# A change to a kernel

A Trainium2 kernel in Tile. Each change is traced through the code before it is run; then its result is given, and at the end why.

## The inputs

From the reference program:

~~~python
D_MODEL = 1024
BATCH = 1
SEQ = 512
DEPTH = 1
DEC_BATCH = 8
DEC_SEQ = 4
PAST_LEN = 2048
PAGE_SIZE = 128
MIX_W = D_MODEL
ATT_W = MIX_W // 2
HG_W = MIX_W - ATT_W
ATT_DH = 64
ATT_H = ATT_W // ATT_DH
DIL_PATTERNS = ((128, 1), (512, 4), (2048, 16))
MAX_WINDOW = 2048
Q_BLOCK = 128
HG_DK = 128
HG_H = HG_W // HG_DK
HG_DV = HG_W // HG_H
HG_CHUNK = 64
N_MEM = 256
X_H = 4
X_DH = 128
X_W = X_H * X_DH
D_FF = 2816
CONV_W = 3
EPS = 1e-6
IN_COLS = 3 * ATT_W + 4 * HG_W
IN_SPLITS = (ATT_W, 2 * ATT_W, 3 * ATT_W, 3 * ATT_W + HG_W, 3 * ATT_W + 2 * HG_W, 3 * ATT_W + 3 * HG_W)
kernel_name = 'hymba_hgrn2_dilated_decoder_step'
_drawn_inputs = setup_inputs
def setup_inputs(seed: int = 0) -> dict:
    key = jax.random.key(seed)
    ks = iter(jax.random.split(key, 40))
    nrm = lambda shape, scale=1.0: jax.random.normal(next(ks), shape, jnp.float32) * scale
    gain = lambda shape: 1.0 + 0.02 * jax.random.normal(next(ks), shape, jnp.float32)
    win_buf = min(MAX_WINDOW, PAST_LEN)
    return {
        'x_prompt': nrm((BATCH, SEQ, D_MODEL)),
        'x_sample': nrm((DEC_BATCH, DEC_SEQ, D_MODEL)),
        'cache_win_k': nrm((DEPTH, DEC_BATCH, win_buf, ATT_H, ATT_DH)),
        'cache_win_v': nrm((DEPTH, DEC_BATCH, win_buf, ATT_H, ATT_DH)),
        'state_hgrn': nrm((DEPTH, DEC_BATCH, HG_H, HG_DK, HG_DV), 0.1),
        'state_ffn_conv': nrm((DEPTH, DEC_BATCH, CONV_W - 1, D_FF)),
        'cache_mem_k': nrm((DEPTH, DEC_BATCH, N_MEM, X_H, X_DH)),
        'cache_mem_v': nrm((DEPTH, DEC_BATCH, N_MEM, X_H, X_DH)),
        'mem_prompt': nrm((BATCH, N_MEM, D_MODEL)),
        'hg_lb_logits': nrm((DEPTH + 1, HG_W)),
        'norm_mix': gain((DEPTH, D_MODEL)),
        'w_in': nrm((DEPTH, D_MODEL, IN_COLS), D_MODEL ** -0.5),
        'att_out_norm': gain((DEPTH, ATT_W)),
        'hg_out_norm': gain((DEPTH, HG_W)),
        'w_out': nrm((DEPTH, MIX_W, D_MODEL), MIX_W ** -0.5),
        'norm_cross': gain((DEPTH, D_MODEL)),
        'norm_mem': gain((DEPTH, D_MODEL)),
        'w_cq': nrm((DEPTH, D_MODEL, X_W), D_MODEL ** -0.5),
        'w_ck': nrm((DEPTH, D_MODEL, X_W), D_MODEL ** -0.5),
        'w_cv': nrm((DEPTH, D_MODEL, X_W), D_MODEL ** -0.5),
        'w_co': nrm((DEPTH, X_W, D_MODEL), X_W ** -0.5),
        'norm_ffn': gain((DEPTH, D_MODEL)),
        'w_gate': nrm((DEPTH, D_MODEL, D_FF), D_MODEL ** -0.5),
        'w_up': nrm((DEPTH, D_MODEL, D_FF), D_MODEL ** -0.5),
        'conv_w': nrm((DEPTH, CONV_W, D_FF), CONV_W ** -0.5),
        'conv_b': nrm((DEPTH, D_FF), 0.01),
        'w_down': nrm((DEPTH, D_FF, D_MODEL), D_FF ** -0.5),
        'norm_final': gain((D_MODEL,)),
    }
def setup_inputs(seed=0):
    import zlib
    import numpy as np
    out = dict(_drawn_inputs(seed))
    spreads = {}
    factors = {'att_out_norm': 4.812,
     'hg_out_norm': 8.0,
     'norm_cross': 8.0,
     'norm_mem': 2.866,
     'norm_ffn': 7.433,
     'conv_b': 34.638,
     'norm_final': 30.057}
    for name, (base, spread) in spreads.items():
        noise = np.random.default_rng([zlib.crc32(name.encode()), seed]).standard_normal(out[name].shape)
        drawn = base * np.exp(spread * noise) if base else spread * noise
        out[name] = __import__('jax').numpy.asarray(drawn.astype(out[name].dtype))
    for name, factor in factors.items():
        out[name] = (out[name] * factor).astype(out[name].dtype)
    return out
~~~

## The kernel

This version passes the check below. Parts that the changes do not touch are left out, as marked.

~~~python
import math
from contextlib import ExitStack
import numpy as np
import concourse.bass as bass
import concourse.tile as tile
from concourse import mybir
from concourse._compat import with_exitstack
F32 = mybir.dt.float32
F32R = mybir.dt.float32r
AF = mybir.ActivationFunctionType
ALU = mybir.AluOpType
AX = mybir.AxisListType
D = 1024
SEQ = 512
NB = 8
TS = 4
NS = NB * TS
N = SEQ + NS
KT = D // 128
PAST = 2048
NMEM = 256
DFF = 2816
FT = DFF // 128
EPS = 1e-6
NH = 8
XH = 4
# ... lines 27 to 31 left out
LEVELS = (1, 2, 4, 8, 16, 32, 64)
FW = 564
NA = 59
ROWS = [16 * i + j for i in range(96) for j in range(TS)] + list(range(1536, 2048))
NR = len(ROWS)
# ... lines 37 to 43 stand in the diff
NCK = NR // 128
VEC_COLS = {}
CST_COLS = {}
def _span(table, name, n):
    at = sum(b - a for a, b in table.values())
    table[name] = (at, at + n)
for _n, _c in (("norm_mix", KT), ("norm_cross", KT), ("norm_mem", KT), ("norm_ffn", KT), ("norm_final", KT),
               ("att_out_norm", 4), ("hg_out_norm", 4), ("lb0", 4), ("lb1", 4), ("conv_w0", FT), ("conv_w1", FT),
               ("conv_w2", FT), ("conv_b", FT)):
# ... lines 53 to 59 stand in the diff
def _counts(d):
    d = np.asarray(d)
    return (((d >= 0) & (d <= 128)).astype(np.int64) + ((d >= 0) & (d <= 512) & (d % 4 == 0))
# ... lines 63 to 66 left out
def _constants():
    c = np.zeros((128, NCST), np.float32)
    def put(name, a):
        lo, hi = CST_COLS[name]
        c[:a.shape[0], lo:hi] = a.reshape(a.shape[0], hi - lo)
# ... lines 72 to 81 left out
    rows = np.array(ROWS)
# ... lines 83 to 99 left out
    put("mask_b", np.stack([level(w) for w in (0, 1, 2)], 1).astype(np.float32))
    put("mask_s", np.stack([level(w) for w in (0, 1, 2)], 1).astype(np.float32))
    put("batch", ((p[:32, None] // TS) == np.arange(NB)[None, :]).astype(np.float32))
    put("h8", (h[:, None] == np.arange(8)[None, :]).astype(np.float32))
# ... lines 104 to 109 stand in the diff
    def __init__(self):
        self.live = []
    def add(self, gen):
        self.live.append(gen)
        return gen
    def pump(self):
        for g in list(self.live):
            if next(g, self) is self:
                self.live.remove(g)
    def drain(self, *gens):
        while any(g in self.live for g in gens):
            self.pump()
@with_exitstack
def tile_decoder_step(ctx: ExitStack, tc: tile.TileContext, xT, memT, kwT, vw, s0, conv_in, mkT, mv, vecs, cst,
# ... lines 124 to 126 left out
    one = ctx.enter_context(tc.tile_pool(name="one", bufs=1))
    act = ctx.enter_context(tc.tile_pool(name="act", bufs=1))
    wgt = ctx.enter_context(tc.tile_pool(name="wgt", bufs=1))
    strm_ctx = ExitStack()
# ... lines 131 to 138 stand in the diff
        return one.tile([128, n], F32, tag=f"small{n}", name=name, bufs=16)
    def PD(name):
        return psum.tile([128, 512], F32, tag="dense", name=name, bufs=2)
    def PX(name):
        return psum.tile([128, 512], F32, tag="aux", name=name, bufs=5)
    def PDEC(name):
        return psum.tile([128, 512], F32, tag="dec", name=name, bufs=1)
    sides = Sides()
    evacs, pending = [], []
    def flush():
        while evacs:
            evacs.pop(0)()
        while pending:
            pending.pop(0)()
    def step():
        flush()
        sides.pump()
# ... lines 156 to 160 left out
    def V(name, i=0):
        return vec[:, VEC_COLS[name][0] + i:VEC_COLS[name][0] + i + 1]
    def C(name):
        return cs[:, CST_COLS[name][0]:CST_COLS[name][1]]
    specs = [w_in[p] for p in range(4)]
    for what, i in MIX_ORDER:
# ... lines 167 to 173 stand in the diff
                specs += [w_up[j], w_gate[j]]
        else:
            specs += [w_down[m][:, 128 * k0:128 * k1] for m in range(KT)]
    class Weights:
        def __init__(self):
            self.raw, self.hl, self.i = {}, {}, 0
        def load(self, i):
            if i < len(specs) and i not in self.raw:
                src = specs[i]
                if len(src.shape) == 2:
                    src = src.rearrange("p (k c) -> p k c", c=128)
# ... lines 185 to 187 left out
                if src.shape[2] != 128:
                    dst = dst.rearrange("p k c -> p (k c)").rearrange("p (k c) -> p k c", c=src.shape[2])
                nc.sync.dma_start(dst, src)
                self.raw[i] = (t, k)
# ... lines 192 to 202 stand in the diff
            return self.hl[self.i]
        def advance(self):
            self.load(self.i + 1)
            self.load(self.i + 2)
            self.load(self.i + 3)
            self.split(self.i + 1)
            self.i += 1
    ws = Weights()
# ... lines 211 to 231 left out
    class Stream:
        def __init__(self):
            self.tiles, self.i, self.n = [], 0, 0
        def load(self):
            if self.n < len(streams):
                src, w = streams[self.n]
                t = strm.tile([128, 4, 256], F32, tag="st", name=f"st{self.n}", bufs=AHEAD)
# ... lines 239 to 241 left out
        def take(self):
            t = self.tiles[self.i]
            self.i += 1
# ... lines 245 to 275 stand in the diff
        nc.vector.scalar_tensor_tensor(lo, src, g, hi.bitcast(F32), op0=ALU.mult, op1=ALU.subtract)
        return hi, lo
    def split_into(hl, src, g, c0, c1):
        hi, lo = (t[:, c0:c1] for t in hl)
        nc.scalar.activation(hi, src, AF.Copy, scale=g)
        nc.vector.scalar_tensor_tensor(lo, src, g, hi.bitcast(F32), op0=ALU.mult, op1=ALU.subtract)
    def split_plain(src, name):
        hi, lo = R(f"{name}h"), R(f"{name}l")
# ... lines 284 to 293 stand in the diff
            nc.scalar.activation(r[:, n0:n0 + m], ps[:, :m], AF.Ln, bias=eps, scale=1.0 / width)
            nc.scalar.activation(r[:, n0:n0 + m], r[:, n0:n0 + m], AF.Exp, scale=-0.5)
    def at_once(gen):
        for _ in gen:
            pass
# ... lines 299 to 314 stand in the diff
    for i in range(KT):
        nc.sync.dma_start(xin[i][:, :N], xT[128 * i:128 * i + 128, :])
        if i == 3:
            ws.load(1)
    mid = CST_COLS["dist"][0]
    nc.sync.dma_start(cs[:, :mid], cst[:, :mid])
    ws.load(2)
    nc.sync.dma_start(cs[:, mid:], cst[:, mid:])
    for _ in range(AHEAD):
# ... lines 324 to 335 stand in the diff
            if scale is None:
                nc.vector.tensor_tensor(out[:, n0:n0 + n], ps[:, :n], r_mix[:, n0:n0 + n], op=ALU.mult)
            else:
                nc.vector.scalar_tensor_tensor(out[:, n0:n0 + n], ps[:, :n], scale, r_mix[:, n0:n0 + n],
                                               op0=ALU.mult, op1=ALU.mult)
        dense(xs, name, evac, after=(lambda: after(out)) if after else None)
        return out
    def by_token(src, name):
        ps = PX(f"pst_{name}")
        for c in range(4):
            nc.tensor.transpose(ps[:, 128 * c:128 * c + 128], src[:, 128 * c:128 * c + 128], C("ident"))
        return ps
    def by_token_s(src, name):
        ps = PX(f"pss_{name}")
        nc.tensor.matmul(ps[:NS, :128], src[:, SEQ:N], C("ident"), start=True, stop=True)
# ... lines 351 to 355 left out
    dbias = C("dbias")
    def fill_qbd(p, q):
        for hh in range(2):
            rows = slice(64 * hh, 64 * hh + 64)
# ... lines 360 to 368 stand in the diff
            s = strm.tile([128, NR + NS], F32, tag="ds", name=f"ds{g}", bufs=2)
            mx = small(f"dmx{g}", 2)
            for hf in range(2):
                ps = PDEC(f"psd{g}{hf}")
                n = HALF + (NS if hf else 0)
                for p in range(4):
                    for qu in range(2):
                        kt = stream.take()
                        for b in range(4):
                            nc.tensor.matmul(ps[32 * b:32 * b + 32, QUART * qu:QUART * qu + QUART],
                                             qbd[:, 4 * g + b, p, :], kt[:, b, :QUART], start=p == 0 and qu == 0,
                                             stop=p == 3, skip_group_check=True)
                        stream.load()
                        if hf and qu:
# ... lines 383 to 390 stand in the diff
                                               op1=ALU.max, accum_out=mx[:, hf:hf + 1])
                if hf:
                    m2 = small(f"dm2{g}")
                    nc.vector.tensor_tensor_reduce(s[:, NR:], ps[:, HALF:n], dbias[:, NR + NS * g:NR + NS * g + NS],
                                                   1.0, NEG, op0=ALU.add, op1=ALU.max, accum_out=m2)
            m1, den = small(f"dm1{g}"), small(f"dden{g}")
# ... lines 397 to 403 left out
        for g in range(2):
# ... lines 405 to 412 left out
                        nc.tensor.transpose(ps[:, 128 * c:128 * c + 128], s[:, 128 * ck:128 * ck + 128], C("ident"))
                    else:
                        nc.tensor.transpose(ps[:NS, 128 * c:128 * c + 128], s[:, NR:NR + NS], C("ident"))
# ... lines 416 to 423 left out
            po = PDEC(f"psdo{g}")
            for ck in range(NCK):
                for fh in range(2):
                    vs = stream.take()
                    for b in range(4):
                        at = 128 * (ck % 4) + 32 * b
                        nc.tensor.matmul(po[32 * b:32 * b + 32, 256 * fh:256 * fh + 256],
# ... lines 431 to 441 stand in the diff
    def own_blocks(out, ps):
        nc.vector.tensor_tensor(out[:, :512].rearrange("p (h d) -> p h d", h=8),
                                ps.rearrange("p (h d) -> p h d", h=8),
                                C("h8")[:, :, None].to_broadcast([128, 8, 64]), op=ALU.mult)
    def decode_finish(out):
        oms = []
        for g in range(2):
            po = PX(f"psdn{g}")
            for b in range(4):
                nc.tensor.matmul(po[32 * b:32 * b + 32, :], pnew[g][:, 32 * b:32 * b + 32], vnew, start=True, stop=True)
            om = A(f"domn{g}")
            own_blocks(om, po)
            oms.append(om)
        yield
        px = PX("psds")
        for g in range(2):
            for p in range(4):
                at = slice(32 * p + 16 * g, 32 * p + 16 * g + 16)
                for i, om in enumerate((om_old[g], oms[g])):
                    nc.tensor.matmul(px[:, at], om[:, 128 * p:128 * p + 128], C("sel8"), start=i == 0, stop=i == 1)
        yield
        nc.scalar.copy(attS, px[:, :128].rearrange("p (q n) -> p q n", q=4))
        flat = attS.rearrange("p q n -> p (q n)")
# ... lines 465 to 471 stand in the diff
    def prompt_attention(p, q, k, v):
        pst = by_token(v, f"v{p}")
# ... lines 474 to 479 left out
        for hh in range(2):
            nc.vector.scalar_tensor_tensor(bias[hh][:, :512], C("dist"), -(2.0 ** -(2 * p + hh + 1)), C("lnc"),
                                           op0=ALU.mult, op1=ALU.add)
        po = PX(f"psO{p}")
        S, P, T, PT = {}, {}, {}, {}
# ... lines 485 to 491 left out
        def softmax(qb):
            nk = 128 * qb + 128
            for hh in range(2):
                pt = P[qb, hh] = A(f"P{p}{qb}{hh}")
                mx, den = small(f"mx{p}{qb}{hh}"), small(f"den{p}{qb}{hh}")
# ... lines 497 to 499 left out
                nc.scalar.activation(pt[:, :nk], pt[:, :nk], AF.Exp, bias=mx, accum_out=den)
                P[qb, hh, "den"] = den
        def normalise(qb):
            nk = 128 * qb + 128
# ... lines 504 to 511 stand in the diff
                for kt in range(qb + 1):
                    sl = slice(128 * kt, 128 * kt + 128)
                    nc.tensor.transpose(T[qb, hh][:, sl], P[qb, hh][:, sl], C("ident"))
        def keep(qb):
            nk = 128 * qb + 128
# ... lines 517 to 534 left out
            yield
        att, sq, r = A(f"att{p}"), A(f"asq{p}"), A(f"ar{p}")
# ... lines 537 to 543 stand in the diff
    lbt = one.tile([128, 4, 4], F32, name="lbt")
    l0 = vec[:, VEC_COLS["lb0"][0]:VEC_COLS["lb0"][1]]
# ... lines 546 to 557 left out
    mixed = [None] * 8
    def hgrn(h, f, q, gt, held):
        sq_, sg_ = A(f"hqs{h}"), A(f"hgs{h}")
# ... lines 561 to 568 left out
        G = A(f"hG{h}")
# ... lines 570 to 584 left out
        def level_ops(w):
            n = N if w <= 2 else SEQ
            def half(t, i):
                return t[:, :n].rearrange("p (b s w) -> p b s w", s=2, w=w)[:, :, i, :]
# ... lines 589 to 597 stand in the diff
            last = half(f, 0)[:, :, w - 1:w].to_broadcast([128, nb, w])
            nc.vector.tensor_tensor(half(f, 1), half(f, 1), last, op=ALU.mult)
            return kq
        def level_products(w, kq):
# ... lines 602 to 622 left out
        kq = level_ops(1)
# ... lines 624 to 628 left out
        ats = sml[:NS, 256:352]
# ... lines 630 to 652 left out
        pst = by_token(v, f"hv{h}")
# ... lines 654 to 658 left out
        st = [A(f"hst{h}{i}", [128, 4, 128]) for i in range(2)]
# ... lines 660 to 665 left out
        vs = sml[:NS, 0:128]
# ... lines 667 to 688 left out
        S = A(f"hS{h}")
        nc.vector.tensor_copy(S[:, :128], U[:, :128])
        for c in range(1, 4):
# ... lines 692 to 703 stand in the diff
            sl = slice(128 * c, 128 * c + 128)
            nc.tensor.matmul(po[:, sl], vtok[:, sl], AT[:, c, :], start=True, stop=c == 0)
# ... lines 706 to 714 stand in the diff
            yield
            for j in range(4):
                b = 4 * i + j
                nc.vector.scalar_tensor_tensor(st[i][:, j, :], st[i][:, j, :], ftots[:, b:b + 1],
                                               pu[:, 128 * j:128 * j + 128], op0=ALU.mult, op1=ALU.add)
        yield from hgrn_norm(h, o, gt)
        for i in range(2):
            nc.sync.dma_start(ss_out[4 * i:4 * i + 4, h].rearrange("b k v -> k b v"), st[i])
    def hgrn_norm(h, o, gt):
        sq = A(f"hsq{h}")
        nc.scalar.activation(sq[:, :N], o[:, :N], AF.Square)
# ... lines 726 to 738 stand in the diff
            nc.sync.dma_start(kT_out[128 * p:128 * p + 128, :], k[:, :N])
            nc.gpsimd.tensor_copy(knew[:, p, :], k[:, SEQ:N])
        kT.append(proj_in(f"k{p}", after=after))
    def project_v(p):
        def after(v):
            nc.sync.dma_start(vT_out[128 * p:128 * p + 128, :], v[:, :N])
            prompts.append(sides.add(prompt_attention(p, qT[p], kT[p], v)))
        proj_in(f"v{p}", after=after)
    def project_hgrn(h):
        held = {}
        f = proj_in(f"hf{h}")
        q = proj_in(f"hq{h}")
        proj_in(f"hg{h}", after=lambda gt: hg.append(sides.add(hgrn(h, f, q, gt, held))))
# ... lines 752 to 757 stand in the diff
                decode = sides.add(decode_attention())
        elif what == "v":
# ... lines 760 to 790 stand in the diff
            nc.scalar.activation(dst, dst, AF.Exp, scale=-0.5)
        yield
    sides.add(at_once(mem_norm()))
    mk = [A(f"mk{i}", [128, 2, NMEM]) for i in range(2)]
    mvt = [A(f"mvt{t}") for t in range(2)]
    for h in range(XH):
        def evac(ps, n0, n, h=h):
            nc.vector.tensor_tensor(mk[h // 2][:, h % 2, :], ps[:, :NMEM], r_mem[:, :NMEM], op=ALU.mult)
            if h % 2:
                i = h // 2
                nc.sync.dma_start(mkT_out[256 * i:256 * i + 256, :].rearrange("(h p) n -> p h n", p=128), mk[i])
# ... lines 802 to 808 stand in the diff
            for t in range(2):
                tok = slice(128 * t, 128 * t + 128)
                for j, (a, b) in enumerate(((xh, hi), (xl, hi), (xh, lo))):
                    nc.tensor.matmul(pcv[t], a[:, tok], b[:, cols], start=(c == 0 and i == 0 and j == 0),
                                     stop=(c == 3 and i == 1 and j == 2))
            if i == 0:
                ws.advance()
            step()
# ... lines 817 to 824 stand in the diff
        nc.sync.dma_start(xt[:, :N], xT[128 * m:128 * m + 128, :])
        x.append(xt)
    def add_to(m):
# ... lines 828 to 842 stand in the diff
    def split_psum(h, ps, c0, c1):
        hi, lo = (t[:, c0:c1] for t in co_hl[h])
        nc.scalar.copy(hi, ps)
        nc.vector.tensor_tensor(lo, ps, hi.bitcast(F32), op=ALU.subtract)
    def softmax_exp(ps, pt, name):
        mx, den = small(f"cmx{name}", 2), small(f"cden{name}", 2)
        nc.vector.tensor_reduce(mx, ps.rearrange("p (a n) -> p a n", a=2), axis=AX.X, op=ALU.max, negate=True)
        for a in range(2):
            sl = slice(256 * a, 256 * a + 256)
            nc.scalar.activation(pt[:, sl], ps[:, sl], AF.Exp, bias=mx[:, a:a + 1], accum_out=den[:, a:a + 1])
        return den
    def softmax_scale(pt, den):
        nc.vector.reciprocal(den, den)
        for a, eng in ((0, nc.vector), (1, nc.gpsimd)):
            sl = slice(256 * a, 256 * a + 256)
            eng.tensor_scalar(pt[:, sl], pt[:, sl], den[:, a:a + 1], None, op0=ALU.mult)
    pss = PDEC("ps_cs")
    def cross_sample_scores(h):
        for g in range(2):
            kt = stream.take()
            for b in range(4):
                nc.tensor.matmul(pss[32 * b:32 * b + 32, 256 * g:256 * g + 256], cqbd[:, 4 * g + b, h, :],
                                 kt[:, b, :], start=g == 0 and h == 0, stop=h == 3, skip_group_check=True)
            stream.load()
    def cross_sample():
        spt = A("csp")
        den = softmax_exp(pss, spt, "s")
# ... lines 870 to 872 left out
        pts = []
# ... lines 874 to 900 left out
        for g in range(2):
            for h in range(XH):
                at = 32 * h + 16 * g
                nc.tensor.matmul(pcs[:, at:at + 16], oms[g][:, 128 * h:128 * h + 128], C("sel4"), start=True,
                                 stop=True)
# ... lines 906 to 970 stand in the diff
    nc.sync.dma_start(cst_in, conv_in)
    last2 = ffn.tile([128, FT, 18], F32, name="last2")
    W = 560
    ssq3 = SumSq("final")
# ... lines 975 to 979 left out
    def ffn_up(j):
# ... lines 981 to 987 left out
        def evac(ps, n0, n):
            if n0 == 0:
                nc.vector.tensor_tensor(ug[:, 2:2 + n], ps[:, :n], r_ffn[:, :n], op=ALU.mult)
            else:
                nc.vector.tensor_tensor(ug[:, 2 + n0:2 + SEQ], ps[:, :SEQ - n0], r_ffn[:, n0:SEQ], op=ALU.mult)
                nc.vector.tensor_tensor(seg(ug)[:, :, 2:6], by_batch(ps[:, SEQ - n0:n]), by_batch(r_ffn[:, SEQ:N]),
                                        op=ALU.mult)
        def conv():
# ... lines 996 to 1004 left out
            nc.gpsimd.tensor_tensor(c[:, :W], c[:, :W], sg[:, :W], op=ALU.mult)
            nc.gpsimd.tensor_tensor(up[:, :SEQ], up[:, :SEQ], c[:, :SEQ], op=ALU.mult)
# ... lines 1007 to 1015 stand in the diff
        for m in range(KT):
            dense([hid[j] for j in range(k0, k1)], f"d{k0}_{m}", add_to(m),
                  after=(lambda m=m: ssq3.add(x[m][:, :N])) if k1 == FT else None)
    for what, k0, k1 in FFN_ORDER:
        if what == "up":
            for j in range(k0, k1):
                ffn_up(j)
        else:
            ffn_down(k0, k1)
# ... lines 1025 to 1031 stand in the diff
                                       op1=ALU.mult)
        nc.sync.dma_start(yT[128 * m:128 * m + 128, :], y[:, :N])
_OUTS = [("yT", (D, N)), ("kT_out", (512, N)), ("vT_out", (512, N)), ("st_out", (HGH, 128, 128)),
# ... lines 1035 to 1095 left out
~~~

## The check

Each version is built for the chip and then run in the instruction-level simulator with its race detector on. The run must end, and the outputs must be finite and agree with the reference within bounds. A version can fail by a data race, a semaphore race, a deadlock, NaN or inf, wrong values, a read of memory that it has not written, or a refusal by the build. The simulator fills memory that was never written with NaN and refuses most reads of bytes that still belong to an earlier tile. Tile gives a tile its slot at its first write; tiles of one tag take their slots in the order in which the code first writes them, while other ready work may be reordered; a deadlock over slots is found when the kernel is built.

## Change 1, to the kernel above

~~~diff
--- before.py
+++ after.py
@@ -37,7 +37,9 @@
 HALF = NR // 2
 QUART = NR // 4
 AHEAD = 5
-BEAT = (4, 5)
+CUTS = ((0, 256), (256, 288))
+CUT_A, CUT_B = slice(0, 256), slice(256, N)
+PACE = (1, 2)
 MIX_ORDER = (("k", 0), ("k", 1), ("k", 2), ("k", 3), ("h", 0), ("v", 0), ("h", 1), ("v", 1), ("h", 2), ("h", 3),
              ("v", 2), ("v", 3))
 WO_ORDER = (4, 5, 6, 0, 1, 7, 2, 3)
@@ -53,7 +55,7 @@
     _span(VEC_COLS, _n, _c)
 for _n, _c in (("ident", 128), ("ones", 128), ("blk64", 128), ("dist", 512), ("lnc", 512), ("dbias", NR + 2 * NS),
                ("mask_a", 96), ("mask_b", 96), ("mask_s", 96), ("batch", NB), ("h8", 8), ("h4", 4), ("sel8", 16),
-               ("sel4", 16)):
+               ("sel4", 16), ("sel32", 32), ("own", 2)):
     _span(CST_COLS, _n, _c)
 NVEC = max(b for _, b in VEC_COLS.values())
 NCST = max(b for _, b in CST_COLS.values())
@@ -104,6 +106,8 @@
     put("h4", (h[:, None] == np.arange(4)[None, :]).astype(np.float32))
     bt = (p // 32) * TS + t
     put("sel8", (bt[:, None] == np.arange(16)[None, :]).astype(np.float32))
+    put("sel32", (p[:, None] % 32 == np.arange(32)[None, :]).astype(np.float32))
+    put("own", ((p[:, None] % 32) // TS == 4 * np.arange(2)[None, :] + p[:, None] // 32).astype(np.float32))
     put("sel4", ((bt[:, None] == np.arange(16)[None, :]) & (h[:, None] < 4)).astype(np.float32))
     return c
 class Sides:
@@ -131,8 +135,8 @@
     strm = strm_ctx.enter_context(tc.tile_pool(name="strm", bufs=1))
     psum = ctx.enter_context(tc.tile_pool(name="psum", bufs=1, space=bass.MemoryType.PSUM))
     ctx.enter_context(tc.manual_schedule())
-    def A(name, shape=None):
-        return act.tile(shape or [128, FW], F32, tag="a", name=name, bufs=NA)
+    def A(name, shape=None, dt=F32):
+        return act.tile(shape or [128, FW], dt, tag="a", name=name, bufs=NA)
     def R(name):
         return act.tile([128, FW], F32R, tag="a", name=name, bufs=NA)[:, :N]
     def small(name, n=1):
@@ -145,7 +149,10 @@
         return psum.tile([128, 512], F32, tag="dec", name=name, bufs=1)
     sides = Sides()
     evacs, pending = [], []
+    holding = [False]
     def flush():
+        if holding[0]:
+            return
         while evacs:
             evacs.pop(0)()
         while pending:
@@ -167,7 +174,9 @@
         specs += [w_in[c + i] for c in {"k": (4,), "v": (8,), "h": (16, 12, 24, 20)}[what]]
     specs += [w_ck[i] for i in range(4)]
     specs += [w_cv[256 * i:256 * i + 256, :].rearrange("(k p) c -> p k c", p=128) for i in range(4)]
-    specs += [w_out[i] for i in range(8)] + [w_cq[i] for i in range(4)] + [w_co[i] for i in range(8)]
+    specs += [w_out[i] for i in range(8)]
+    resident = range(len(specs), len(specs) + 12)
+    specs += [w_cq[i] for i in range(4)] + [w_co[i] for i in range(8)]
     for what, k0, k1 in FFN_ORDER:
         if what == "up":
             for j in range(k0, k1):
@@ -192,11 +201,20 @@
         def split(self, i):
             if i < len(specs) and i not in self.hl:
                 raw, k = self.raw[i]
-                hi = wgt.tile([128, 8, 128], F32R, tag="whi", name=f"wh{i}", bufs=2)
-                lo = wgt.tile([128, 8, 128], F32R, tag="wlo", name=f"wl{i}", bufs=2)
-                nc.scalar.copy(hi[:, :k, :], raw[:, :k, :])
-                nc.vector.tensor_tensor(lo[:, :k, :], raw[:, :k, :], hi[:, :k, :].bitcast(F32), op=ALU.subtract)
-                self.hl[i] = (hi, lo)
+                self.hl[i] = []
+                if i in resident:
+                    tiles = [(A(f"wh{i}_{c}", [128, 4, 128], F32R), A(f"wl{i}_{c}", [128, 4, 128], F32R), c, c + 4)
+                             for c in range(0, k, 4)]
+                else:
+                    tiles = [(wgt.tile([128, 8, 128], F32R, tag="whi", name=f"wh{i}", bufs=2),
+                              wgt.tile([128, 8, 128], F32R, tag="wlo", name=f"wl{i}", bufs=2), 0, k)]
+                for hi, lo, k0, k1 in tiles:
+                    n = k1 - k0
+                    nc.scalar.copy(hi[:, :n, :], raw[:, k0:k1, :])
+                    nc.vector.tensor_tensor(lo[:, :n, :], raw[:, k0:k1, :], hi[:, :n, :].bitcast(F32),
+                                            op=ALU.subtract)
+                    self.hl[i] += [(hi[:, j, :], lo[:, j, :]) for j in range(n)]
+                self.whole = tiles
         def take(self):
             self.load(self.i)
             self.split(self.i)
@@ -245,31 +263,41 @@
             return t
     stream = Stream()
     def passes(ps, w, xs, n0, n, order, between):
-        hi, lo = w
         for at, i in enumerate(order):
-            xh, xl = xs[i]
+            (hi, lo), (xh, xl) = w[i], xs[i]
             for j, (a, b) in enumerate(((hi, xh), (hi, xl), (lo, xh))):
-                nc.tensor.matmul(ps[:, :n], a[:, i, :], b[:, n0:n0 + n], start=(at == 0 and j == 0),
+                nc.tensor.matmul(ps[:, :n], a, b[:, n0:n0 + n], start=(at == 0 and j == 0),
                                  stop=(at == len(order) - 1 and j == 2))
-            if at == len(order) // 2 - 1:
+            if at == (len(order) + 1) // 2 - 1:
                 between()
-    def dense(xs, name, evac, cuts=((0, 272), (272, 272)), after=None, order=None):
+    def half(w, xs, name, evac, cut, order=None, advance=True):
+        n0, n = cut
+        ps = (PX if holding[0] else PD)(f"ps_{name}_{n0}")
+        def between():
+            while evacs and not holding[0]:
+                evacs.pop(0)()
+            if advance:
+                ws.advance()
+            flush()
+            if len(xs) > 4:
+                sides.pump()
+        passes(ps, w, xs, n0, n, order or range(len(xs)), between)
+        evacs.append(lambda: evac(ps, n0, n))
+        sides.pump()
+    def dense(xs, name, evac, cuts=CUTS, after=None, order=None):
         w = ws.take()
-        for c, (n0, n) in enumerate(cuts):
-            ps = PD(f"ps_{name}_{n0}")
-            def between():
-                while evacs:
-                    evacs.pop(0)()
-                if c == 0:
-                    ws.advance()
-                flush()
-                if len(xs) > 4:
-                    sides.pump()
-            passes(ps, w, xs, n0, n, order or range(len(xs)), between)
-            evacs.append(lambda ps=ps, n0=n0, n=n: evac(ps, n0, n))
-            sides.pump()
+        for c, cut in enumerate(cuts):
+            half(w, xs, name, evac, cut, order, c == 0)
         if after is not None:
             pending.append(after)
+    def dense_by_half(xs, count, name, evac, after):
+        held = []
+        for c, cut in enumerate(CUTS):
+            for m in range(count):
+                if c == 0:
+                    held.append(ws.take())
+                half(held[m], xs, f"{name}{m}", lambda ps, n0, n, m=m: evac(m, ps, n0, n), cut, None, c == 0)
+                pending.append(lambda m=m, c=c: after(m, c))
     def split_scaled(src, g, name):
         hi, lo = R(f"{name}h"), R(f"{name}l")
         nc.scalar.activation(hi, src, AF.Copy, scale=g)
@@ -284,10 +312,8 @@
         nc.scalar.copy(hi, src)
         nc.vector.tensor_tensor(lo, src, hi.bitcast(F32), op=ALU.subtract)
         return hi, lo
-    def rsqrt_rows(acc, n, mat, width, r, name):
-        w = 272 if n == N else 512
-        for n0 in range(0, n, w):
-            m = min(w, n - n0)
+    def rsqrt_rows(acc, c0, c1, mat, width, r, name):
+        for n0, m in ((c0, c1 - c0),) if c1 - c0 <= 512 else CUTS:
             ps = PX(f"psr_{name}_{n0}")
             nc.tensor.matmul(ps[:, :m], mat, acc[:, n0:n0 + m], start=True, stop=True)
             yield
@@ -299,16 +325,16 @@
         yield from ()
     class SumSq:
         def __init__(self, name):
-            self.acc, self.name, self.i = A(f"acc_{name}"), name, 0
-        def add(self, src):
-            n = src.shape[1]
-            if self.i == 0:
-                nc.scalar.activation(self.acc[:, :n], src, AF.Square)
+            self.acc, self.name, self.seen = A(f"acc_{name}"), name, {}
+        def add(self, src, n0=0):
+            n = n0 + src.shape[1]
+            i = self.seen[n0] = self.seen.get(n0, -1) + 1
+            if i == 0:
+                nc.scalar.activation(self.acc[:, n0:n], src, AF.Square)
             else:
-                sq = A(f"sq_{self.name}_{self.i}")
-                nc.scalar.activation(sq[:, :n], src, AF.Square)
-                nc.vector.tensor_tensor(self.acc[:, :n], self.acc[:, :n], sq[:, :n], op=ALU.add)
-            self.i += 1
+                sq = A(f"sq_{self.name}_{n0}_{i}")
+                nc.scalar.activation(sq[:, n0:n], src, AF.Square)
+                nc.vector.tensor_tensor(self.acc[:, n0:n], self.acc[:, n0:n], sq[:, n0:n], op=ALU.add)
     nc.sync.dma_start(vec, vecs)
     xin = [A(f"x_{i}") for i in range(KT)]
     ws.load(0)
@@ -324,12 +350,30 @@
         stream.load()
     xs, ssq = [], SumSq("mix")
     for i in range(KT):
-        if i == 1:
+        xs.append(split_scaled(xin[i][:, :N], V("norm_mix", i), f"xm{i}"))
+        if i == 0:
             ws.split(0)
-        xs.append(split_scaled(xin[i][:, :N], V("norm_mix", i), f"xm{i}"))
-        ssq.add(xin[i][:, :N])
     r_mix = A("r_mix")
-    sides.add(at_once(rsqrt_rows(ssq.acc, N, C("ones"), D, r_mix, "mix")))
+    def mix_norm():
+        holding[0] = True
+        yield
+        part = A("acc_mix2")
+        for i in range(KT):
+            if i < 4:
+                ssq.add(xin[i][:, :N])
+            else:
+                sq = part if i == 4 else A(f"sq_mix_{i}")
+                nc.scalar.activation(sq[:, :N], xin[i][:, :N], AF.Square)
+                if i > 4:
+                    nc.gpsimd.tensor_tensor(part[:, :N], part[:, :N], sq[:, :N], op=ALU.add)
+        nc.vector.tensor_tensor(ssq.acc[:, :N], ssq.acc[:, :N], part[:, :N], op=ALU.add)
+        yield
+        yield
+        for _ in rsqrt_rows(ssq.acc, 0, N, C("ones"), D, r_mix, "mix"):
+            pass
+        holding[0] = False
+    sides.add(mix_norm())
+    sides.pump()
     def proj_in(name, scale=None, after=None):
         out = A(name)
         def evac(ps, n0, n):
@@ -360,9 +404,10 @@
             at = 8 * p + 4 * hh
             nc.gpsimd.tensor_copy(qbd[rows, :, p, at:at + 4], q[rows, SEQ:N].rearrange("p (b t) -> p b t", t=TS))
     beats = [0]
-    def beat():
+    def pace():
         beats[0] += 1
-        return beats[0] % BEAT[1] < BEAT[0]
+        for _ in range(PACE[beats[0] % len(PACE)]):
+            yield
     def decode_attention():
         dec_p = []
         for g in range(2):
@@ -383,8 +428,7 @@
                             for b in range(4):
                                 nc.tensor.matmul(ps[32 * b:32 * b + 32, HALF:n], qbd[:, 4 * g + b, p, :],
                                                  knew[:, p, :], start=False, stop=p == 3, skip_group_check=True)
-                        if beat():
-                            yield
+                        yield from pace()
                 yield
                 nc.vector.tensor_tensor_reduce(s[:, HALF * hf:HALF * hf + HALF], ps[:, :HALF],
                                                dbias[:, HALF * hf:HALF * hf + HALF], 1.0, NEG, op0=ALU.add,
@@ -431,11 +475,13 @@
                                          pts[ck // 4][:, at:at + 32], vs[:, b, :], start=ck == 0 and fh == 0,
                                          stop=ck == NCK - 1, skip_group_check=True)
                     stream.load()
-                    if beat():
-                        yield
+                    yield from pace()
             yield
             own_blocks(om_old[g], po)
             nc.vector.tensor_copy(pnew[g], pts[1][:NS, 384:512])
+        while None in mixed[:4]:
+            yield
+        yield from decode_finish(mixed)
     om_old = [A(f"dom{g}") for g in range(2)]
     pnew = [one.tile([NS, 128], F32, name=f"pnew{g}") for g in range(2)]
     attS = one.tile([128, 4, NS], F32, name="attS")
@@ -465,7 +511,7 @@
         sq, r = A("dsq"), A("dr")
         nc.scalar.activation(sq[:, :128], flat, AF.Square)
         yield
-        yield from rsqrt_rows(sq, 128, C("blk64"), 64, r, "attS")
+        yield from rsqrt_rows(sq, 0, 128, C("blk64"), 64, r, "attS")
         nc.vector.tensor_tensor(flat, flat, r[:, :128], op=ALU.mult)
         for p in range(4):
             split_into(out[p], attS[:, p, :], V("att_out_norm", p), SEQ, N)
@@ -504,8 +550,7 @@
             for hh in range(2):
                 den = P[qb, hh, "den"]
                 nc.vector.reciprocal(den, den)
-                eng = nc.vector if hh else nc.gpsimd
-                eng.tensor_scalar(P[qb, hh][:, :nk], P[qb, hh][:, :nk], den, None, op0=ALU.mult)
+                nc.vector.tensor_scalar(P[qb, hh][:, :nk], P[qb, hh][:, :nk], den, None, op0=ALU.mult)
         def turn(qb):
             for hh in range(2):
                 T[qb, hh] = PX(f"psT{p}{qb}{hh}")
@@ -537,7 +582,7 @@
         nc.scalar.copy(att[:, :SEQ], po)
         nc.scalar.activation(sq[:, :SEQ], po, AF.Square)
         yield
-        yield from rsqrt_rows(sq, SEQ, C("blk64"), 64, r, f"att{p}")
+        yield from rsqrt_rows(sq, 0, SEQ, C("blk64"), 64, r, f"att{p}")
         nc.vector.tensor_tensor(att[:, :SEQ], att[:, :SEQ], r[:, :SEQ], op=ALU.mult)
         mixed[p] = (R(f"am{p}h"), R(f"am{p}l"))
         split_into(mixed[p], att[:, :SEQ], V("att_out_norm", p), 0, SEQ)
@@ -589,9 +634,9 @@
             kq = A(f"kq{h}_{w}")
             nb = n // (2 * w)
             if w == 1:
-                nc.gpsimd.tensor_copy(half(kq, 0), half(k, 0))
+                nc.vector.tensor_copy(half(kq, 0), half(k, 0))
             else:
-                nc.gpsimd.tensor_tensor(half(kq, 0), half(k, 0), half(G, 0), op=ALU.mult)
+                nc.vector.tensor_tensor(half(kq, 0), half(k, 0), half(G, 0), op=ALU.mult)
             nc.vector.tensor_tensor(half(kq, 1), half(q, 1), half(f, 1), op=ALU.mult)
             last = half(f, 1)[:, :, w - 1:w].to_broadcast([128, nb, w])
             nc.gpsimd.tensor_tensor(half(G, 0), half(G, 0), last, op=ALU.mult)
@@ -692,12 +737,15 @@
             sl = slice(128 * c, 128 * c + 128)
             nc.vector.scalar_tensor_tensor(S[:, sl], S[:, 128 * c - 128:128 * c], ftot[:, c:c + 1], U[:, sl],
                                            op0=ALU.mult, op1=ALU.add)
-        pos = PX(f"psos{h}")
-        nc.tensor.matmul(pos[:, :NS], vs, ats[:, :32], start=True, stop=False, skip_group_check=True)
-        for b in range(NB):
-            nc.tensor.matmul(pos[:, 4 * b:4 * b + 4], st[b // 4][:, b % 4, :], q[:, SEQ + 4 * b:SEQ + 4 * b + 4],
-                             start=False, stop=b == NB - 1, skip_group_check=True)
-        yield
+        pin = PX(f"psin{h}")
+        for i in range(2):
+            for j in range(4):
+                nc.tensor.matmul(pin[32 * j:32 * j + 32, 128 * i:128 * i + 128], q[:, SEQ:N], st[i][:, j, :],
+                                 start=True, stop=True)
+        yield
+        inter = A(f"hin{h}", [128, 2, 128])
+        nc.vector.tensor_tensor(inter, pin[:, :256].rearrange("p (g v) -> p g v", g=2),
+                                C("own")[:, :, None].to_broadcast([128, 2, 128]), op=ALU.mult)
         nc.sync.dma_start(st_out[h], S[:, 384:512])
         po = PX(f"pso{h}")
         for c in range(4):
@@ -706,9 +754,14 @@
             if c:
                 nc.tensor.matmul(po[:, sl], S[:, 128 * c - 128:128 * c], q[:, sl], start=False, stop=True)
         o = A(f"ho{h}")
+        yield
+        nc.scalar.copy(o[:, :SEQ], po)
+        pos = PX(f"psos{h}")
+        nc.tensor.matmul(pos[:, :NS], vs, ats[:, :32], start=True, stop=False)
+        for i in range(2):
+            nc.tensor.matmul(pos[:, :NS], inter[:, i, :], C("sel32"), start=False, stop=i == 1)
+        yield
         nc.scalar.copy(o[:, SEQ:N], pos[:, :NS])
-        yield
-        nc.scalar.copy(o[:, :SEQ], po)
         for i in range(2):
             pu = PX(f"psu{h}{i}")
             nc.tensor.matmul(pu, ks, vm[i][:NS].rearrange("p b v -> p (b v)"), start=True, stop=True)
@@ -726,13 +779,32 @@
         nc.vector.tensor_tensor(o[:, :N], o[:, :N], gt[:, :N], op=ALU.mult)
         r = A(f"hr{h}")
         yield
-        yield from rsqrt_rows(sq, N, C("ones"), 128, r, f"hg{h}")
+        yield from rsqrt_rows(sq, 0, N, C("ones"), 128, r, f"hg{h}")
         nc.vector.tensor_tensor(o[:, :N], o[:, :N], r[:, :N], op=ALU.mult)
         mixed[4 + h] = split_plain(o[:, :N], f"om{h}")
     sides.add(lower_bound())
     qT = []
     for p in range(4):
         qT.append(proj_in(f"q{p}", 64.0 ** -0.5, after=lambda q, p=p: fill_qbd(p, q)))
+    mems, mem_acc = [], []
+    def memory_in():
+        acc = SumSq("mem")
+        mem_acc.append(acc.acc)
+        mraw = []
+        for i in range(4):
+            m = A(f"mem{i}")
+            nc.sync.dma_start(m[:, :512].rearrange("p (a n) -> p a n", a=2),
+                              memT[256 * i:256 * i + 256, :].rearrange("(a p) n -> p a n", p=128))
+            mraw.append(m)
+            yield
+        for i in range(4):
+            m, hi_lo = mraw[i], (R(f"mmh{i}"), R(f"mml{i}"))
+            for a in range(2):
+                cut = slice(256 * a, 256 * a + 256)
+                split_into(hi_lo, m[:, cut], V("norm_mem", 2 * i + a), 256 * a, 256 * a + 256)
+                mems.append(tuple(t[:, cut] for t in hi_lo))
+                acc.add(m[:, cut])
+                yield
     kT, prompts, hg = [], [], []
     def project_k(p):
         def after(k):
@@ -752,6 +824,8 @@
         proj_in(f"hv{h}", after=lambda v: held.update(v=v))
     decode = None
     for what, i in MIX_ORDER:
+        if what == "h" and i == 3:
+            mem_side = sides.add(memory_in())
         if what == "k":
             project_k(i)
             if decode is None:
@@ -760,31 +834,14 @@
             project_v(i)
         else:
             project_hgrn(i)
-    mems, acc = [], SumSq("mem")
-    mem_hl = [(R(f"mmh{i}"), R(f"mml{i}")) for i in range(4)]
-    mraw = []
-    for i in range(4):
-        m = A(f"mem{i}")
-        nc.sync.dma_start(m[:, :512].rearrange("p (a n) -> p a n", a=2),
-                          memT[256 * i:256 * i + 256, :].rearrange("(a p) n -> p a n", p=128))
-        mraw.append(m)
-    for i in range(4):
-        m = mraw[i]
-        for a in range(2):
-            k = 2 * i + a
-            src, cut = m[:, 256 * a:256 * a + 256], slice(256 * a, 256 * a + 256)
-            hi, lo = mem_hl[i][0][:, cut], mem_hl[i][1][:, cut]
-            nc.scalar.activation(hi, src, AF.Copy, scale=V("norm_mem", k))
-            nc.vector.scalar_tensor_tensor(lo, src, V("norm_mem", k), hi.bitcast(F32), op0=ALU.mult, op1=ALU.subtract)
-            mems.append((hi, lo))
-            acc.add(src)
+    sides.drain(mem_side)
     r_mem = A("r_mem")
     r_tok = one.tile([128, 4], F32, name="r_tok")
     def mem_norm():
         ps = PX("psr_mem")
-        nc.tensor.matmul(ps[:, :NMEM], C("ones"), acc.acc[:, :NMEM], start=True, stop=True)
+        nc.tensor.matmul(ps[:, :NMEM], C("ones"), mem_acc[0][:, :NMEM], start=True, stop=True)
         for t in range(2):
-            nc.tensor.matmul(ps[:, NMEM + 2 * t:NMEM + 2 * t + 2], acc.acc[:, 128 * t:128 * t + 128],
+            nc.tensor.matmul(ps[:, NMEM + 2 * t:NMEM + 2 * t + 2], mem_acc[0][:, 128 * t:128 * t + 128],
                              C("ones")[:, :2], start=True, stop=True)
         for dst, src in ((r_mem[:, :NMEM], ps[:, :NMEM]), (r_tok, ps[:, NMEM:NMEM + 4])):
             nc.scalar.activation(dst, src, AF.Ln, bias=eps, scale=1.0 / D)
@@ -802,7 +859,8 @@
         dense(mems, f"ck{h}", evac, cuts=((0, NMEM),))
     pcv = [PD(f"ps_cv{t}") for t in range(2)]
     for c in range(4):
-        hi, lo = (t.rearrange("p k c -> p (k c)") for t in ws.take())
+        ws.take()
+        hi, lo = (t.rearrange("p k c -> p (k c)") for t in ws.whole[0][:2])
         for i in range(2):
             xh, xl = mems[2 * c + i]
             cols = slice(512 * i, 512 * i + 512)
@@ -817,8 +875,7 @@
     for t in range(2):
         nc.vector.tensor_scalar(mvt[t][:, :512], pcv[t], r_tok[:, 2 * t:2 * t + 1], None, op0=ALU.mult)
         nc.sync.dma_start(mv_out[128 * t:128 * t + 128, :], mvt[t][:, :512])
-    sides.drain(decode, *prompts)
-    sides.drain(sides.add(decode_finish(mixed)), *hg)
+    sides.drain(decode, *prompts, *hg)
     x = []
     for m in range(KT):
         xt = A(f"xr{m}")
@@ -828,15 +885,27 @@
         def evac(ps, n0, n):
             nc.vector.tensor_tensor(x[m][:, n0:n0 + n], x[m][:, n0:n0 + n], ps[:, :n], op=ALU.add)
         return evac
-    ssq, cx = SumSq("cross"), []
-    def after_out(m):
-        cx.append(split_scaled(x[m][:, :N], V("norm_cross", m), f"cx{m}"))
-        ssq.add(x[m][:, :N])
+    class NextNorm:
+        def __init__(self, gain, name):
+            self.gain, self.name, self.ssq, self.r = gain, name, SumSq(name), A(f"r_{name}")
+            self.hl = [None] * KT
+        def take(self, m, c):
+            n0, n = CUTS[c]
+            if self.hl[m] is None:
+                self.hl[m] = (R(f"{self.name}{m}h"), R(f"{self.name}{m}l"))
+            split_into(self.hl[m], x[m][:, n0:n0 + n], V(self.gain, m), n0, n0 + n)
+            self.ssq.add(x[m][:, n0:n0 + n], n0)
+        def rows(self, c):
+            n0, n = CUTS[c]
+            return at_once(rsqrt_rows(self.ssq.acc, n0, n0 + n, C("ones"), D, self.r, self.name))
+    cross_in = NextNorm("norm_cross", "cx")
     for m in range(KT):
-        dense(mixed, f"wo{m}", add_to(m), after=lambda m=m: after_out(m), order=WO_ORDER)
+        dense(mixed, f"wo{m}", lambda ps, n0, n, m=m: (add_to(m)(ps, n0, n), cross_in.take(m, int(n0 > 0))),
+              order=WO_ORDER)
     flush()
-    r_cross = A("r_cross")
-    sides.add(at_once(rsqrt_rows(ssq.acc, N, C("ones"), D, r_cross, "cross")))
+    r_cross = cross_in.r
+    sides.add(cross_in.rows(0))
+    sides.add(cross_in.rows(1))
     cqbd = one.tile([128, NB, 4, 32], F32, tag="qbd", name="qbd_mem", bufs=1)
     nc.gpsimd.memset(cqbd, 0.0)
     co_hl = [(R(f"coh{h}"), R(f"col{h}")) for h in range(XH)]
@@ -906,65 +975,64 @@
         yield
         for h in range(XH):
             split_psum(h, pcs[:, 32 * h:32 * h + 32], SEQ, N)
-    def cross_prompt(h, cq):
-        Ps, dens, ps = [], [], []
-        for half in range(2):
-            ps.append(PX(f"ps_cp{h}{half}"))
+    def cross_prompt(h, part):
+        ps = PX(f"ps_cp{h}{part}")
+        for a in range(2):
+            qb = 2 * part + a
+            nc.tensor.matmul(ps[:, 256 * a:256 * a + 256], cqT[h][:, 128 * qb:128 * qb + 128],
+                             mk[h // 2][:, h % 2, :], start=True, stop=True)
+        if part:
+            cross_sample_scores(h)
+        yield
+        pt = A(f"cp{h}{part}")
+        den = softmax_exp(ps, pt, f"{h}{part}")
+        yield
+        softmax_scale(pt, den)
+        yield
+        pst = PX(f"ps_cpt{h}{part}")
+        for c in range(2):
             for a in range(2):
-                qb = 2 * half + a
-                nc.tensor.matmul(ps[half][:, 256 * a:256 * a + 256], cq[:, 128 * qb:128 * qb + 128],
-                                 mk[h // 2][:, h % 2, :], start=True, stop=True)
-        cross_sample_scores(h)
-        yield
-        for half in range(2):
-            pt = A(f"cp{h}{half}")
-            dens.append(softmax_exp(ps[half], pt, f"{h}{half}"))
-            Ps.append(pt)
-        yield
-        for half in range(2):
-            softmax_scale(Ps[half], dens[half])
-        yield
-        pts = []
+                nc.tensor.transpose(pst[:, 256 * c + 128 * a:256 * c + 128 * a + 128],
+                                    pt[:, 256 * a + 128 * c:256 * a + 128 * c + 128], C("ident"))
+        yield
+        ptt = A(f"cpt{h}{part}")
+        if part:
+            nc.vector.tensor_copy(ptt[:, :512], pst)
+        else:
+            nc.scalar.copy(ptt[:, :512], pst)
+        yield
+        po = PX(f"ps_cpo{h}{part}")
         for c in range(2):
-            pst = PX(f"ps_cpt{h}{c}")
-            for qb in range(4):
-                at = 256 * (qb % 2) + 128 * c
-                nc.tensor.transpose(pst[:, 128 * qb:128 * qb + 128], Ps[qb // 2][:, at:at + 128], C("ident"))
-            pt = A(f"cpt{h}{c}")
-            if c:
-                nc.vector.tensor_copy(pt[:, :512], pst)
-            else:
-                nc.scalar.copy(pt[:, :512], pst)
-            pts.append(pt)
-        yield
-        po = PX(f"ps_cpo{h}")
-        for c in range(2):
-            nc.tensor.matmul(po, mvt[c][:, 128 * h:128 * h + 128], pts[c][:, :512], start=c == 0, stop=c == 1)
-        yield
-        split_psum(h, po, 0, SEQ)
-    cross = []
-    for h in range(XH):
-        cq = A(f"cq{h}")
-        def evac(ps, n0, n, cq=cq):
-            nc.vector.scalar_tensor_tensor(cq[:, n0:n0 + n], ps[:, :n], 128.0 ** -0.5, r_cross[:, n0:n0 + n],
-                                           op0=ALU.mult, op1=ALU.mult)
-        def after(h=h, cq=cq):
-            nc.gpsimd.tensor_copy(cqbd[:, :, h, 4 * h:4 * h + 4], cq[:, SEQ:N].rearrange("p (b t) -> p b t", t=TS))
-            cross.append(sides.add(cross_prompt(h, cq)))
-        dense(cx, f"cq{h}", evac, after=after)
+            nc.tensor.matmul(po[:, :256], mvt[c][:, 128 * h:128 * h + 128], ptt[:, 256 * c:256 * c + 256],
+                             start=c == 0, stop=c == 1)
+        yield
+        split_psum(h, po[:, :256], 256 * part, 256 * part + 256)
+    cross = [[], []]
+    cqT = [A(f"cq{h}") for h in range(XH)]
+    def cq_evac(h, ps, n0, n):
+        nc.vector.scalar_tensor_tensor(cqT[h][:, n0:n0 + n], ps[:, :n], 128.0 ** -0.5, r_cross[:, n0:n0 + n],
+                                       op0=ALU.mult, op1=ALU.mult)
+    def cq_after(h, c):
+        if c:
+            nc.gpsimd.tensor_copy(cqbd[:, :, h, 4 * h:4 * h + 4],
+                                  cqT[h][:, SEQ:N].rearrange("p (b t) -> p b t", t=TS))
+        cross[c].append(sides.add(cross_prompt(h, c)))
+    dense_by_half(cross_in.hl, XH, "cq", cq_evac, cq_after)
     flush()
     sides.pump()
-    cross.append(sides.add(cross_sample()))
-    sides.drain(*cross)
-    ssq2, ux = SumSq("ffn"), []
-    def after_co(m):
-        ux.append(split_scaled(x[m][:, :N], V("norm_ffn", m), f"ux{m}"))
-        ssq2.add(x[m][:, :N])
-    for m in range(KT):
-        dense(co_hl, f"co{m}", add_to(m), after=lambda m=m: after_co(m))
+    cross[1].append(sides.add(cross_sample()))
+    sides.drain(*cross[0])
+    ffn_in = NextNorm("norm_ffn", "ux")
+    def co_after(m, c):
+        ffn_in.take(m, c)
+        if m == KT - 1:
+            flush()
+            sides.add(ffn_in.rows(c))
+            if c == 0:
+                sides.drain(*cross[1])
+    dense_by_half(co_hl, KT, "co", lambda m, ps, n0, n: add_to(m)(ps, n0, n), co_after)
     flush()
-    r_ffn = A("r_ffn")
-    sides.add(at_once(rsqrt_rows(ssq2.acc, N, C("ones"), D, r_ffn, "ffn")))
+    r_ffn, ux = ffn_in.r, ffn_in.hl
     strm_ctx.close()
     ffn = ctx.enter_context(tc.tile_pool(name="ffn", bufs=1))
     cst_in = ffn.tile([128, FT, 16], F32, name="conv_state")
@@ -1007,9 +1075,8 @@
             nc.gpsimd.tensor_tensor(by_batch(up[:, SEQ:N]), by_batch(up[:, SEQ:N]), seg(c)[:, :, 0:4], op=ALU.mult)
             sides.add(finish())
         def finish():
-            yield
-            yield
-            yield
+            for _ in range(6):
+                yield
             hid[j] = split_plain(up[:, :N], f"h{j}")
         dense(ux, f"g{j}", evac, after=conv)
     def ffn_down(k0, k1):
@@ -1025,7 +1092,7 @@
     flush()
     nc.sync.dma_start(conv_out, last2)
     r_fin = A("r_fin")
-    sides.drain(sides.add(rsqrt_rows(ssq3.acc, N, C("ones"), D, r_fin, "final")))
+    sides.drain(sides.add(rsqrt_rows(ssq3.acc, 0, N, C("ones"), D, r_fin, "final")))
     for m in range(KT):
         y = A(f"y{m}")
         nc.vector.scalar_tensor_tensor(y[:, :N], x[m][:, :N], V("norm_final", m), r_fin[:, :N], op0=ALU.mult,
~~~

### Trace

1. Hunks in order:
 - `CUTS` replaces 272/272 by 256/288; `BEAT` becomes `PACE`.
 - Constants `sel32` (32 columns) and `own` (2) widen `cs` by 136 bytes.
 - `A` takes a dtype; `holding` gates `flush`.
 - `resident` puts the split halves of 12 weights (4 w_cq, 8 w_co) in tag `a`.
 - `hl[i]` becomes a list of pairs, with `whole` beside it.
 - `passes`, `half`, `dense`, `dense_by_half` and `rsqrt_rows` take column ranges; `SumSq` counts per start column.
 - `mix_norm` moves the first sum of squares into a side.
 - Decode uses `pace` and ends in `decode_finish`. Some elementwise work moves between gpsimd and vector.
 - hgrn's state read uses `pin`, `inter`, `pos`.
 - `memory_in` becomes a side started at h3.
 - `NextNorm`, `cross_prompt(h, part)` and the co loop run by halves; `finish` yields six times.

2. PSUM widths. 288 fp32 are 1152 bytes, inside a 2048-byte bank. `rsqrt_rows` on 0..544 takes the `CUTS` branch; 0..128, 0..512, 0..256 and 256..544 take one pass. The ranges cover all 544 columns.

3. Weight list. For k=8 non-resident, `hl[i]` holds 8 pairs `hi[:, j, :]`. A w_cq entry makes two pairs of [128,4,128] tiles; 512 elements fit FW=564. A w_co entry has 4 k-tiles, since `co_hl` has four, so it makes one pair. Does `ws.whole` name the right entry in the cv loop? During ck3, `advance` splits i+1, cv0, and then increments. cv0's `take` finds it present and leaves `whole` alone. Each later `advance` comes after `whole` is read. At c=0, c=1 and c=3 it is the current weight.

4. Late binding. `half` is a function, so each `evacs` lambda keeps its own `ps, n0, n`. `dense_by_half` binds `m` and `c` by default arguments. The name `half` inside `level_ops` is local.

5. `mix_norm`. The first pump sets `holding[0]` before q0. q0's first half takes a PX tile; its middle pump forms the sums, and its end pump stops at the next yield. The second half takes another PX tile. Its middle pump runs `rsqrt_rows` (two more PX tiles, four of five) and clears the flag. The q0 evacs run in q1's middle, after r_mix is written. `part` is written at i==4 before gpsimd adds to it; all operands are SBUF.

6. hgrn state read. For i, j: `pin[32*j:32*j+32, 128*i:...]` gets q(32 tokens)ᵀ · state of batch 4i+j. The i=1 start flag clears bits over bank and quadrant, but the Trainium skill's PSUM page says data stays, and the i=0 group is already complete. `own` is 1 where (p%32)//4 equals 4g + p//32: row 0, g=0 gives 0==0; row 32+4, g=0 gives 1==1; row 96+28, g=1 gives 7==4+3. `sel32` adds the four quadrants back to token p%32. That equals the removed eight small products. All 128 rows by 256 columns of `pin` are written before the masked read. `st` is updated only later, behind Tile's dependency. vector reads one PSUM operand and one SBUF operand, which is legal. The copy of `pos` to `o[:, SEQ:N]` now comes after its group, before hgrn_norm.

7. Decode end. `while None in mixed[:4]: yield` waits in emission only; the prompt sides advance in the same pump, so it ends. `decode_finish` then writes columns SEQ..N of tiles whose 0..512 belong to the prompts. The drain before the residual loads covers decode, prompts and hg.

8. Memory side. `sides.drain(mem_side)` finishes `mems` and `mem_acc[0]` before ck. `acc.add(m[:, cut])` has n0=0 and 256 columns, first with Square, then added. During h3 it adds 4 raw, 8 split, one accumulator and one square tile while the 16 xm tiles live. Do 59 slots suffice? The other live tiles include left-out hgrn and prompt tiles; the sum cannot be formed, so this risk remains.

9. Cross by halves. `cross_prompt` has seven stages: scores, exp, scale, transpose, copy, product, split. Part 0 reads cqT columns 0..256 and part 1 reads 256..512, each added after its evac. PX held after a pump is s4 and s6, or s1: at most two or so of five. `pss` starts at g=0, h=0; g=1, h=0 finds cleared bits and overwrites. `cross_sample` is added after a pump has emitted h=3's scores.

10. Slots at the start of cq c=1: x 8, mk 2, mvt 2, cx 16, r 1, cqT 4, wcq 16, wco0 2 = 51. Then `co_hl[0]` 2, one `cpt` and one `cp` tile: about 55. wcq0 leaves after m=0, so later trips are lower. In co at c=0, m=7: x 8, co_hl 8, ux 16, wco 16, accumulator and square 2, with a margin for temporaries: about 55. Both fit 59.

11. Does co's c=1 read finished `co_hl` columns? `co_after(7, 0)` holds `sides.drain(*cross[1])`, yet it is pending work that runs in `between` of c=1, m=0. With four k-tiles, `(4 + 1) // 2 - 1` = 1, so the six products for heads 0 and 1, columns 256..544, are issued before the drain. Heads 0 and 1, columns 256..512: cp(0,1) and cp(1,1) were added during cq c=1 m=1 and m=2 or just after, and eight further pumps (one per co half, as `len(xs) > 4` is false) finish them. Columns 512..544 come from `cross_sample`'s last stage, which must fall within those eight pumps.

12. Correction to the cause in step 11: what matters is `cross_sample`'s yield count. Printed are the softmax start, `pcs`, one yield and the split; lines 870 to 872 and 874 to 900 are left out. Stages of the cp kind would give about seven or eight, so eight pumps may be just enough. The printed lines do not settle it.

13. Norm rows. `cross_in.rows(0/1)` are pumped in cq0's first middle, before any cq evac. `ffn_in.rows(1)` is added in the last flush and pumped in the middle of the first ffn dense, before its evac. `self.seen[n0]` starts at 0 for each half, so each half's accumulator is written first by Square.

14. FFN. Six yields fit in the eight pumps of one `ffn_up`; the drain before `ffn_down` stands in left-out lines. `strm_ctx.close()` comes after cross_sample was drained.

15. Weighing. No certain fault was found. The riskiest new access is the read of `co_hl` columns 512..544 ahead of the late drain; only the eight end-of-half `sides.pump()` calls close it, if the stage count is eight or fewer. Otherwise the first failure would be a read of unwritten memory. Second is slot pressure in h3, which would be a deadlock at build. The forecast is a pass with moderate doubt.

Verdict before the run: it passes the check (chance of passing: 66 in 100).

### Result

The version passed the check.

## Why change 1 passed

A near version read memory that it had not written, or went out of bounds:

~~~text
RuntimeError: Attempt to read data for sbuf tensor r_mix_149 (id: 44) accessed memory that's uninitialized
~~~

From that version to this one:

~~~diff
--- before.py
+++ after.py
@@ -150,5 +150,8 @@
     sides = Sides()
     evacs, pending = [], []
+    holding = [False]
     def flush():
+        if holding[0]:
+            return
         while evacs:
             evacs.pop(0)()
@@ -270,7 +273,7 @@
     def half(w, xs, name, evac, cut, order=None, advance=True):
         n0, n = cut
-        ps = PD(f"ps_{name}_{n0}")
+        ps = (PX if holding[0] else PD)(f"ps_{name}_{n0}")
         def between():
-            while evacs:
+            while evacs and not holding[0]:
                 evacs.pop(0)()
             if advance:
@@ -353,4 +356,5 @@
     r_mix = A("r_mix")
     def mix_norm():
+        holding[0] = True
         yield
         part = A("acc_mix2")
@@ -365,7 +369,10 @@
         nc.vector.tensor_tensor(ssq.acc[:, :N], ssq.acc[:, :N], part[:, :N], op=ALU.add)
         yield
+        yield
         for _ in rsqrt_rows(ssq.acc, 0, N, C("ones"), D, r_mix, "mix"):
             pass
+        holding[0] = False
     sides.add(mix_norm())
+    sides.pump()
     def proj_in(name, scale=None, after=None):
         out = A(name)
~~~

The easiest place to break was the first read of `r_mix`. This change moves the sum of squares into the side `mix_norm`, so `r_mix` is emitted only after some pumps, while q0's evacuation multiplies by `r_mix[:, n0:n0 + n]`.

In the near version nothing held the evacuations and no pump preceded q0. The middle pump of q0's first half reached the first yield, and its end pump formed the sums. The middle of the second half then ran `evacs.pop(0)()` before its pump could emit `rsqrt_rows`. That is the message: `r_mix_149` read while uninitialized. The rule comes from the message and the code: Tile cannot order a read behind a write emitted later.

Here `while evacs and not holding[0]` and the early return in `flush` keep q0's evacuations queued. The extra `sides.pump()` sets `holding[0] = True` before q0. The first half's two pumps form the sums and stop at the added yield. The second half's middle pump writes both parts of `r_mix` and clears the flag. The evacuations run in q1's middle.

Both q0 products sit in PX tiles meanwhile; with two `psr_mix` tiles that makes four of five. The two dense PSUM slots stay free for q1.

On a chip. No chip run of this version is shown, and a pass in the simulator leaves that open.

The trace in hindsight. The forecast was right. Step 5 decided it: it followed the flag through q0's pumps and placed the evacuations after `r_mix` is written. One clause of step 14 is false: no drain before `ffn_down` stands in left-out lines. The body of `ffn_down` and the loop over `FFN_ORDER` are printed in full between the listing and the diff, and neither drains. That each `hid[j]` exists in time rests on the left-out `FFN_ORDER` and on the pumps. Step 3 lists "c=0, c=1 and c=3"; the same argument covers c=2. Step 15 ranked another access as riskiest: the six products before the late drain. Recounted, `cross_sample` gets eight pumps there, and the drain of `cross[0]` adds none, because head 3's part 0 ends in its seventh pump. The pass settles that its left-out stages fit in this schedule, and that the slots of step 8 do not deadlock. Steps 8 and 12 rested on left-out lines; the "about 55" totals in step 10 are estimates.

To carry over. When a normaliser's computation is moved into a generator that is pumped between matmuls, count the pumps by hand and check that every queued evacuation reading it is emitted after its write, and that the held products have enough PSUM slots.
